# A change to a kernel

A Trainium2 kernel in Tile for eight cores. Each change is traced through the code before it is run; then its result is given, and at the end why.

## The inputs

From the reference program:

~~~python
D_MODEL = 1024
BATCH = 1
SEQ = 256
DEPTH = 2
DEC_BATCH = 1
DEC_SEQ = 1024
PAST_LEN = 128
HEAD_DIM = 64
D_MIX = D_MODEL
D_DIL = 3 * D_MIX // 8
D_NA = D_MIX // 4
D_CONV = D_MIX - D_DIL - D_NA
N_DIL_HEADS = D_DIL // HEAD_DIM
N_NA_HEADS = D_NA // HEAD_DIM
D_IN = 3 * D_MIX
CONV_WIDTH = 3
DIL_BRANCHES = ((128, 1), (512, 4), (2048, 16))
DIL_BLOCK = 128
GRID_W = 64
NA_ROWS = 8
NA_COLS = 16
NA_COL_BLOCK = 16
NA_KEY_COLS = 32
ROPE_THETA = 10000.0
D_FF = -(-8 * D_MODEL // (3 * 256)) * 256
RMS_EPS = 1e-6
kernel_name = 'hybrid_bidir_conv_dilated_natten_encoder'
_drawn_inputs = setup_float32
def setup_float32(seed: int = 0) -> dict:
    key = jax.random.key(0)
    ks = jax.random.split(key, 14)
    nrm = lambda k, shape, scale: jax.random.normal(k, shape, jnp.float32) * scale
    gain = lambda k: 1.0 + 0.05 * jax.random.normal(k, (DEPTH, D_MODEL), jnp.float32)
    return {
        'x_prompt': nrm(ks[0], (BATCH, SEQ, D_MODEL), 1.0),
        'x_sample': nrm(ks[1], (DEC_BATCH, DEC_SEQ, D_MODEL), 1.0),
        'g_pre_mix': gain(ks[2]),
        'w_in': nrm(ks[3], (DEPTH, D_MODEL, D_IN), D_MODEL ** -0.5),
        'conv_w': nrm(ks[4], (DEPTH, CONV_WIDTH, D_CONV), CONV_WIDTH ** -0.5),
        'rpb': nrm(ks[5], (DEPTH, N_NA_HEADS, 2 * NA_ROWS - 1, 2 * NA_COLS - 1), 0.2),
        'w_out': nrm(ks[6], (DEPTH, D_MIX, D_MODEL), D_MIX ** -0.5),
        'g_post_mix': gain(ks[7]),
        'g_pre_ffn': gain(ks[8]),
        'w_gate': nrm(ks[9], (DEPTH, D_MODEL, D_FF), D_MODEL ** -0.5),
        'w_up': nrm(ks[10], (DEPTH, D_MODEL, D_FF), D_MODEL ** -0.5),
        'w_down': nrm(ks[11], (DEPTH, D_FF, D_MODEL), D_FF ** -0.5),
        'g_post_ffn': gain(ks[12]),
    }
def setup_float32(seed=0):
    import zlib
    import numpy as np
    out = dict(_drawn_inputs(seed))
    spreads = {}
    factors = {}
    for name, (base, spread) in spreads.items():
        noise = np.random.default_rng([zlib.crc32(name.encode()), seed]).standard_normal(out[name].shape)
        drawn = base * np.exp(spread * noise) if base else spread * noise
        out[name] = __import__('jax').numpy.asarray(drawn.astype(out[name].dtype))
    for name, factor in factors.items():
        out[name] = (out[name] * factor).astype(out[name].dtype)
    return out
def setup_inputs():
    return {k: jnp.asarray(v).astype(jnp.bfloat16) for k, v in setup_float32(0).items()}
~~~

## The kernel

This version passes the check below.

~~~python
from contextlib import ExitStack
import numpy as np
import ml_dtypes
import concourse.bass as bass
from concourse import mybir
from concourse.bass import AP
from concourse.libnrt import PhysicalAddress, get_dma_mask_from_physical, logical_to_physical_core_id
BF = mybir.dt.bfloat16
F32 = mybir.dt.float32
ACTF = mybir.ActivationFunctionType
OP = mybir.AluOpType
ET = mybir.EngineType
NEG = -1e30
EPS = 1e-6
QUARTERS = 4
GROUPS = {"A": (0, 192), "B": (192, 128)}
NT = 320
NA_START = ((0, 0, 2, 3), (0, 1, 3, 3))
RPB_ROW = 2048
RPB_AT = 800
def input_shard_spec():
    tok = ("core_a", "core_b")
    return {
        "x_prompt": (None, tok, None),
        "x_sample": (None, tok, None),
        "rpb": (None, "hbm", None, None),
        "conv_w": (None, None, "hbm"),
        "w_gate": (None, None, "hbm"),
        "w_up": (None, None, "hbm"),
        "w_down": (None, "hbm", None),
    }
def _bf(a):
    return np.ascontiguousarray(np.asarray(a, np.float32).astype(ml_dtypes.bfloat16))
def _dil_mask(q, k):
    d = np.abs(q[:, None] - k[None, :])
    n = np.zeros(d.shape, np.int64)
    for w, r in ((128, 1), (512, 4), (2048, 16)):
        half = w // (2 * r)
        n += (d % r == 0) & (d <= half * r)
    return np.where(n > 0, 8.0 * np.log(np.maximum(n, 1)), NEG)
def _na_mask(q, k, rows):
    wr = min(8, rows)
    rs = np.clip(q // 64 - wr // 2, 0, rows - wr)
    cs = np.clip(q % 64 - 8, 0, 48)
    kr, kc = k // 64, k % 64
    ok = (kr[None] >= rs[:, None]) & (kr[None] < rs[:, None] + wr)
    ok &= (kc[None] >= cs[:, None]) & (kc[None] < cs[:, None] + 16)
    return np.where(ok, 0.0, NEG)
def _tables():
    ks, kp = np.arange(1024), np.arange(256)
    inv = 1.0 / (10000.0 ** (np.arange(0, 64, 2) / 64.0))
    md = np.zeros((4, 128, 2, 1024))
    mn = np.zeros((4, 128, 2, 640))
    mdp = np.zeros((4, 128, 256))
    mnp = np.zeros((4, 128, 256))
    cs = np.zeros((4, 128, 2, NT))
    for t in range(4):
        for i in range(2):
            q = 256 * t + 128 * i + np.arange(128)
            md[t, :, i] = _dil_mask(q, ks)
            mn[t, :, i] = _na_mask(q, 128 * NA_START[i][t] + np.arange(640), 16)
        q = 64 * t + np.arange(64)
        mdp[t] = np.tile(_dil_mask(q, kp), (2, 1))
        mnp[t] = np.tile(_na_mask(q, kp, 4), (2, 1))
        pos = np.concatenate([64 * t + np.arange(64), 256 * t + np.arange(256)])
        ang = pos[None, :] * inv[np.arange(128) % 32][:, None]
        cs[t, :, 0], cs[t, :, 1] = np.cos(ang), np.sin(ang)
    ident = np.eye(128)
    flip = np.zeros((128, 128))
    for m in range(128):
        flip[m, m - m % 64 + 63 - m % 64] = 1.0
    rot = np.zeros((128, 128))
    for m in range(128):
        if m % 64 < 32:
            rot[m + 32, m] = -1.0
        else:
            rot[m - 32, m] = 1.0
    return dict(
        md=_bf(md.reshape(4 * 128, 2048)), mn=_bf(mn.reshape(4 * 128, 1280)),
        mdp=_bf(mdp.reshape(4 * 128, 256)), mnp=_bf(mnp.reshape(4 * 128, 256)),
        cs=_bf(cs.reshape(4 * 128, 2 * NT)),
        cid=_bf(np.concatenate([ident, rot, flip], axis=1)),
        idf=np.ascontiguousarray(ident.astype(np.float32)),
    )
def _physical(arm, rank):
    chip = arm.logical - arm.logical % 8
    return logical_to_physical_core_id(chip + rank, arm.node_id_4 & 1, trn_type="TRN2")
def _engines(arm, ranks, per):
    free = {r: get_dma_mask_from_physical(arm.pa.phys, _physical(arm, r)) for r in ranks}
    taken, masks = 0, {}
    for r in sorted(ranks, key=lambda r: bin(free[r]).count("1")):
        mine = [e for e in range(16) if (free[r] & ~taken) >> e & 1][:per]
        assert len(mine) == per
        masks[r] = sum(1 << e for e in mine)
        taken |= masks[r]
    return masks
def kernel(tc, ins, outs):
    nc = tc.nc
    tabs = {k: nc.inline_tensor(v, name="tab_" + k) for k, v in _tables().items()}
    pid = nc.partition_id()
    f = pid % 2
    t = pid // 2
    es = ExitStack()
    cp = es.enter_context(tc.sbuf_pool(name="const", bufs=1))
    ap_ = es.enter_context(tc.sbuf_pool(name="acts", bufs=1))
    tp = es.enter_context(tc.sbuf_pool(name="tmp", bufs=2))
    ps = es.enter_context(tc.psum_pool(name="ps", bufs=2))
    def psum_mm(shape, dt=F32):
        return ps.tile(shape, dt, name="mm", tag="mm", bufs=3)
    def psum_sc(shape, dt=F32):
        return ps.tile(shape, dt, name="sc", tag="sc", bufs=2)
    misc = ps.tile([128, 512], F32, name="misc", bufs=1)
    BC = {"A": misc[:, 128:320], "B": misc[:, 320:448]}
    SUMS = {"A": misc[:, 448:450], "B": misc[:, 450:452]}
    n_o = [0]
    def psum_o():
        n_o[0] ^= 1
        return misc[:, 64 * n_o[0]:64 * n_o[0] + 64]
    xT = {g: ap_.tile([128, 8, GROUPS[g][1]], BF, name="xT" + g) for g in GROUPS}
    hT = {g: ap_.tile([128, 11, GROUPS[g][1]], BF, name="hT" + g) for g in GROUPS}
    hf = {g: hT[g][:].rearrange("p a b -> p (a b)") for g in GROUPS}
    xr = [(hf["A"][0:64, 0:1024], 64, "A", 0), (hf["A"][:, 1024:2048], 128, "A", 64),
          (hf["B"][:, 0:1024], 128, "B", 0)]
    cid = cp.tile([128, 384], BF, name="cid")
    nc.sync.dma_start(out=xr[1][0], in_=ins["x_sample"][0, 0:128, :])
    nc.sync.dma_start(out=xr[0][0], in_=ins["x_prompt"][0, :, :])
    nc.sync.dma_start(out=cid[:], in_=tabs["cid"][:, :])
    ident, rot, flip = cid[:, 0:128], cid[:, 128:256], cid[:, 256:384]
    vrow = cp.tile([128, 128], BF, name="vrow")
    nc.vector.memset(vrow[:], 0.0)
    rsb = tp.tile([4, RPB_ROW], BF, name="rsb", tag="sm", bufs=3)
    nc.vector.memset(rsb[:], 0.0)
    warm = cp.tile([128, 1], F32, name="warm")
    nc.vector.memset(warm[:], 0.0)
    nc.scalar.activation(warm[:], warm[:], ACTF.Exp)
    gnames = ["g_pre_mix", "g_post_mix", "g_pre_ffn", "g_post_ffn"]
    def load_gains(which):
        for gi in which:
            nc.sync.dma_start(
                out=vrow[gi * 16:(gi + 1) * 16, :],
                in_=ins[gnames[gi]][:, :].rearrange("l (k p) -> (l k) p", p=128))
    load_gains((0, 1, 2, 3))
    cwv = ins["conv_w"]
    nc.sync.dma_start(out=vrow[64:70, :], in_=cwv[:, :, 0:128].rearrange("l i c -> (l i) c"))
    nc.sync.dma_start(out=vrow[96:102, 0:64], in_=cwv[:, :, 128:192].rearrange("l i c -> (l i) c"))
    rp = nc.dram_tensor("rpb_pad", [4, RPB_ROW], BF)
    nc.sync.dma_start(
        out=rsb[:, RPB_AT:RPB_AT + 465],
        in_=ins["rpb"][:, :, :, :].rearrange("l h a b -> (l h) (a b)"))
    rflat = rp[:, :].flatten()
    onec = cp.tile([128, 2], BF, name="onec")
    nc.vector.memset(onec[:, 0:1], 1.0 / 1024)
    nc.vector.memset(onec[:, 1:2], 0.25 / 1024)
    onesf = cp.tile([128, 128], F32, name="onesf")
    nc.vector.memset(onesf[:], 1.0)
    mhalf = cp.tile([128, 3], F32, name="mhalf")
    nc.vector.memset(mhalf[:], -0.5)
    R = [cp.tile([128, w], BF, name="R%d" % i) for i, w in enumerate((12288, 11264, 11264, 8192))]
    WO = cp.tile([128, 4, 1024], BF, name="WO")
    def view(r, lo, k, c):
        return R[r][:, lo:lo + k * c].rearrange("p (k c) -> p k c", c=c)
    def win_views(r, rc, c):
        return dict(K=view(r, 0, 8, 384), V=view(r, 3072, 8, 320), Q=view(r, 5632, 8, 256),
                    C=view(rc, c, 8, 384), B=view(rc, c + 3072, 8, 192))
    WIN = [win_views(0, 0, 7680), win_views(3, 1, 0)]
    WG, WU, WD = view(1, 0, 8, 1408), view(2, 0, 8, 1408), view(0, 0, 11, 1024)
    flight = []
    def bulk(out, in_, cost):
        d = nc.sync.dma_start(out=out, in_=in_).ins
        total = 0.0
        for old, c in reversed(flight):
            total += c
            if total > 4.0:
                tc.add_manual_dep(
                    d, old.name,
                    mybir.DependencyInfo(mybir.DependencyClass.Sync, mybir.DependencyReason.DATA),
                    reason="bound the loads in flight")
                break
        flight.append((d, cost))
    def load_win(l, which):
        w = ins["w_in"][l].rearrange("(k p) c -> p k c", p=128)
        segs = dict(
            K=((0, 192, 384, 192), (192, 64, 128, 192), (256, 128, 1408, 128)),
            V=((0, 192, 768, 192), (192, 128, 1664, 128)),
            Q=((0, 128, 0, 192), (128, 128, 1152, 128)),
            C=((0, 128, 2304, 192), (128, 128, 2688, 192), (256, 64, 2432, 192), (320, 64, 2816, 192)),
            B=((0, 192, 1920, 192),),
        )
        for name in which:
            for to, width, off, stride in segs[name]:
                for k in (0, 4):
                    bulk(WIN[l][name][:, k:k + 4, to:to + width],
                         w[:, k:k + 4, bass.ds(f * stride + off, width)], width / 175)
    def load_wout(l):
        w = ins["w_out"][l]
        for dst, at, step, n in ((WO[:, 0, :], 0, 192, 128), (WO[:, 1, :], 384, 128, 128), (WO[:, 2, :], 640, 192, 128),
                                 (WO[0:64, 3, :], 128, 192, 64), (WO[64:128, 3, :], 768, 192, 64)):
            bulk(dst, w[bass.ds(f * step + at, n), :], n / 160)
    def load_cols(dst, w, l, half):
        c = slice(half * 704, half * 704 + 704)
        for k in range(8):
            bulk(dst[:, k, c], ins[w][l, k * 128:(k + 1) * 128, c], 0.5)
    def load_gate_up(l):
        for half in range(2):
            load_cols(WG, "w_gate", l, half)
            load_cols(WU, "w_up", l, half)
    def load_down(l):
        for k in range(11):
            bulk(WD[:, k, :], ins["w_down"][l, k * 128:(k + 1) * 128, :], 0.73)
    cs = cp.tile([128, 2, NT], BF, name="cs")
    load_win(0, "K")
    nc.sync.dma_start(out=xr[2][0], in_=ins["x_sample"][0, 128:256, :])
    nc.sync.dma_start(out=rp[:, :], in_=rsb[:])
    nc.sync.dma_start(
        out=cs[:], in_=tabs["cs"][bass.ds(t * 128, 128), :].rearrange("p (a n) -> p a n", a=2))
    idf = cp.tile([128, 128], F32, name="idf")
    nc.sync.dma_start(out=idf[:], in_=tabs["idf"][:, :])
    load_win(0, "VQC")
    md = cp.tile([128, 2, 1024], BF, name="md")
    mdp = cp.tile([128, 256], BF, name="mdp")
    mnp = cp.tile([128, 256], BF, name="mnp")
    nc.sync.dma_start(out=mdp[:], in_=tabs["mdp"][bass.ds(t * 128, 128), :])
    nc.sync.dma_start(out=mnp[:], in_=tabs["mnp"][bass.ds(t * 128, 128), :])
    nc.sync.dma_start(
        out=md[:], in_=tabs["md"][bass.ds(t * 128, 128), :].rearrange("p (a n) -> p a n", a=2))
    load_win(0, "B")
    Bs = cp.tile([128, 2, 2, 640], BF, name="Bs")
    Bp = cp.tile([128, 256], BF, name="Bp")
    E_, EP_ = 592, 160 + 93
    biasw = {}
    def toeplitz(dst, start, parts, dims):
        s = rflat[start - 63:start - 62]
        nc.sync.dma_start(
            out=dst, in_=AP(tensor=s.tensor, offset=s.offset, ap=[[1, parts], *dims]))
    KVS = ap_.tile([128, 8, 448], BF, name="KVS")
    spare = KVS[:].rearrange("p a b -> p (a b)")
    def load_bias(l):
        at = R[3][:] if l == 0 else spare
        WF = at[:, 0:2 * E_].rearrange("p (a b) -> p a b", a=2)
        WPF = at[:, 1184:1184 + EP_]
        mn = at[:, 1440:2720].rearrange("p (a b) -> p a b", a=2)
        c0 = 2 * l * RPB_ROW + RPB_AT + 7 * 31 + 15
        for rr in range(2):
            toeplitz(WF[rr * 64:(rr + 1) * 64, :, :], c0 - 62 - rr * 31 - 186, 64,
                     [[RPB_ROW, 2], [1, E_]])
        for h in range(2):
            toeplitz(WPF[h * 64:(h + 1) * 64, :], c0 + h * RPB_ROW - 93, 64, [[1, EP_]])
        nc.sync.dma_start(
            out=mn, in_=tabs["mn"][bass.ds(t * 128, 128), :].rearrange("p (a n) -> p a n", a=2))
        biasw[l] = (WF, WPF, mn)
    def bias_steps(l, eng):
        WF, WPF, mn = biasw[l]
        W = tp.tile([128, 2, E_], BF, name="Wt", tag="sm", bufs=3)
        WP = tp.tile([128, EP_], BF, name="WPt", bufs=1)
        for h in range(2):
            for a in (0, E_ // 2):
                p = psum_mm([128, E_ // 2])
                nc.tensor.matmul(p[:], lhsT=flip, rhs=WF[:, h, a:a + E_ // 2], start=True, stop=True)
                nc.scalar.activation(W[:, h, a:a + E_ // 2], p[:], ACTF.Copy, scale=8.0)
        p = psum_mm([128, EP_])
        nc.tensor.matmul(p[:], lhsT=flip, rhs=WPF, start=True, stop=True)
        nc.scalar.activation(WP[:], p[:], ACTF.Copy, scale=8.0)
        w = WP[:, bass.ds((3 - t) * 31, 160)]
        wap = AP(tensor=w.tensor, offset=w.offset, ap=[w.ap[0], [31, 4], [1, 64]],
                 runtime_checks=w.runtime_checks, dep_tracking_offset=WP[:, 0:1].offset)
        eng.tensor_tensor(
            Bp[:].rearrange("p (a b) -> p a b", b=64), wap,
            mnp[:].rearrange("p (a b) -> p a b", b=64), OP.add)
        at = (4 - 2 * ((pid + 4) // 6) - pid // 6, 3 - (pid + 4) // 6 - 2 * (pid // 6))
        for i in range(2):
            for h in range(2):
                w = W[:, h, bass.ds(at[i] * 62, 343)]
                wap = AP(tensor=w.tensor, offset=w.offset, ap=[w.ap[0], [31, 10], [1, 64]],
                         runtime_checks=w.runtime_checks, dep_tracking_offset=W[:, h, 0:1].offset)
                eng.tensor_tensor(
                    Bs[:, h, i, :].rearrange("p (a b) -> p a b", b=64), wap,
                    mn[:, i, :].rearrange("p (a b) -> p a b", b=64), OP.add)
    load_bias(0)
    def per_group(name, k):
        return {g: ap_.tile([128, k, GROUPS[g][1]], BF, name=name + g) for g in GROUPS}
    hn = per_group("hn", 8)
    yT = per_group("yT", 4)
    mo = per_group("mo", 8)
    mr1 = per_group("mr1", 8)
    mr2 = per_group("mr2", 8)
    QZ = {"S": ap_.tile([128, 2, 256], BF, name="QZS"), "P": ap_.tile([128, 2, 64], BF, name="QZP")}
    QN = {"S": ap_.tile([128, 2, 256], BF, name="QNS"), "P": ap_.tile([128, 2, 64], BF, name="QNP")}
    Q2 = {"S": ap_.tile([128, 256], BF, name="Q2S"), "P": ap_.tile([128, 64], BF, name="Q2P")}
    for q in (QZ, QN, Q2):
        for x in q.values():
            nc.vector.memset(x[:], 0.0)
    kv = {g: ap_.tile([128, 704], BF, name="kv" + g) for g in GROUPS}
    kP = ap_.tile([128, 3, 64], BF, name="kP")
    vP = ap_.tile([64, 320], BF, name="vP")
    NAW = ap_.tile([128, 2, 5, 256], BF, name="NAW")
    KP = ap_.tile([128, 4, 192], BF, name="KP")
    VP = ap_.tile([128, 2, 320], BF, name="VP")
    u = ap_.tile([128, 2, 324], BF, name="u")
    edge = ap_.tile([128, 3, 4], BF, name="edge")
    halo = ap_.tile([128, 2, 4], BF, name="halo")
    nc.vector.memset(u[:], 0.0)
    nc.vector.memset(edge[:], 0.0)
    def send(cc, sem, per, plan):
        for arm in tc.SwitchCoreId([ET.Pool], n=512):
            todo = plan(arm.logical % 8)
            masks = _engines(arm, [r for r, _ in todo], per)
            transfers = []
            for r, copies in todo:
                pa = PhysicalAddress.from_phys(_physical(arm, r))
                transfers.append(bass.RemoteDMATransfer(
                    dma_engine_mask=masks[r],
                    pieces=[([s_], [bass.Dst(d_, rid=pa.rid, pnc=pa.pnc, write_sem=sem.sem)])
                            for s_, d_ in copies]))
            cc.remote_dma_fused(transfers)
    def same_half(me):
        return [me % 2 + 2 * q for q in range(4)]
    def na_copies(g, block, r):
        return [(kv[g][:, 448:704], NAW[:, i, block - NA_START[i][r // 2], :])
                for i in range(2) if 0 <= block - NA_START[i][r // 2] < 5]
    def send_kv_a(cc, sem):
        def plan(me):
            q = me // 2
            return [(r, [(kv["A"][:, 0:448], KVS[:, 2 * q, :]), *na_copies("A", 2 * q, r), (kP[:], KP[:, q, :]),
                         (vP[:], VP[64 * (q % 2):64 * (q % 2) + 64, q // 2, :])]) for r in same_half(me)]
        send(cc, sem, 4, plan)
    def send_kv_b(cc, sem):
        def plan(me):
            b = 2 * (me // 2) + 1
            return [(r, [(kv["B"][:, 0:448], KVS[:, b, :]), *na_copies("B", b, r)]) for r in same_half(me)]
        send(cc, sem, 4, plan)
    def send_edges(cc, sem):
        def plan(me):
            q = me // 2
            return [((me + 2) % 8, [(edge[:, 1 if q < 3 else 2, :], halo[:, 0, :])]),
                    ((me - 2) % 8, [(edge[:, 0 if q > 0 else 2, :], halo[:, 1, :])])]
        send(cc, sem, 4, plan)
    def send_pair(cc, d, s, sem):
        send(cc, sem, 16, lambda me: [(me ^ 1, [(s, d)])])
    def inv_rms(dst, src, parts, n):
        e = tp.tile([128, 3], F32, name="rs")
        nc.vector.tensor_scalar(e[:parts, :n], src, EPS, None, OP.add)
        nc.gpsimd.tensor_tensor(dst, e[:parts, :n], mhalf[:parts, :n], OP.pow)
    def rstd_bcast(sq, g, half=False):
        n = GROUPS[g][1]
        tiles = [(a, min(128, n - a)) for a in range(0, n, 128)]
        ssp = SUMS[g]
        for ti, (a, w) in enumerate(tiles):
            for k in range(8):
                nc.tensor.matmul(ssp[:w, ti:ti + 1], lhsT=sq[:, k, a:a + w],
                                 rhs=onec[:, 1:2] if half else onec[:, 0:1],
                                 start=(k == 0), stop=(k == 7))
        r2 = tp.tile([128, 3], F32, name="r2")
        for ti, (a, w) in enumerate(tiles):
            inv_rms(r2[:w, ti:ti + 1], ssp[:w, ti:ti + 1], w, 1)
        dg = tp.tile([128, 2, 128], F32, name="dg")
        bc = BC[g]
        for ti, (a, w) in enumerate(tiles):
            nc.vector.tensor_scalar(dg[:w, ti, :w], idf[:w, :w], r2[:w, ti:ti + 1], None, OP.mult)
            nc.tensor.matmul(bc[:, a:a + w], lhsT=onesf[:w, :], rhs=dg[:w, ti, :w], start=True, stop=True)
        return bc
    def prenorm(gi, l, g):
        n = GROUPS[g][1]
        sq = tp.tile([128, 8, n], BF, name="sq", tag="sm", bufs=3)
        for h in range(2):
            nc.scalar.activation(sq[:, 4 * h:4 * h + 4, :], xT[g][:, 4 * h:4 * h + 4, :], ACTF.Square)
        bc = rstd_bcast(sq, g)
        for k in range(8):
            nc.vector.scalar_tensor_tensor(hn[g][:, k, :], xT[g][:, k, :], gcol(gi, l, k), bc, OP.mult, OP.mult)
    def postnorm(mr, gi, l, g, half):
        n = GROUPS[g][1]
        m = tp.tile([128, 8, n], BF, name="m", tag="sm", bufs=3)
        sq = tp.tile([128, 8, n], BF, name="sq", tag="sm", bufs=3)
        for h in range(2):
            sl = slice(4 * h, 4 * h + 4)
            nc.vector.tensor_tensor(m[:, sl, :], mo[g][:, sl, :], mr[:, sl, :], OP.add)
            nc.scalar.activation(sq[:, sl, :], m[:, sl, :], ACTF.Square)
        bc = rstd_bcast(sq, g, half)
        for h in range(2):
            sl = slice(4 * h, 4 * h + 4)
            for k in range(4 * h, 4 * h + 4):
                nc.vector.scalar_tensor_tensor(
                    m[:, k, :], m[:, k, :], ghalf(gi, l, k) if half else gcol(gi, l, k), bc, OP.mult, OP.mult)
            nc.vector.tensor_tensor(xT[g][:, sl, :], xT[g][:, sl, :], m[:, sl, :], OP.add)
    vps = psum_mm([128, 128], BF)
    nc.tensor.transpose(vps[:], vrow[:], ident)
    vec = cp.tile([128, 128], F32, name="vec")
    nc.vector.tensor_copy(vec[:], vps[:])
    vech = cp.tile([128, 128], F32, name="vech")
    nc.vector.tensor_scalar(vech[:], vec[:], 0.5, None, OP.mult)
    def gcol(gi, l, k):
        return vec[:, gi * 16 + l * 8 + k:gi * 16 + l * 8 + k + 1]
    def ghalf(gi, l, k):
        return vech[:, gi * 16 + l * 8 + k:gi * 16 + l * 8 + k + 1]
    x0s = tp.tile([128, 3], F32, name="x0s", bufs=1)
    x0r = tp.tile([128, 3], F32, name="x0r", bufs=1)
    def first_norm(b):
        x, rows, g, c = xr[b]
        junk = tp.tile([128, 1024], BF, name="junk", tag="pr", bufs=3)
        nc.scalar.activation(junk[:rows, :], x, ACTF.Square, scale=1.0 / 32, accum_out=x0s[:rows, b:b + 1])
        inv_rms(x0r[:rows, b:b + 1], x0s[:rows, b:b + 1], rows, 1)
        xn = tp.tile([128, 1024], BF, name="xn", tag="pr", bufs=3)
        nc.vector.tensor_scalar(xn[:rows, :], x, x0r[:rows, b:b + 1], None, OP.mult)
        pt = psum_mm([128, 8, 128], BF)
        for k in range(8):
            nc.tensor.transpose(pt[:, k, :rows], xn[:rows, k * 128:(k + 1) * 128], ident[:rows, :rows])
        nc.vector.tensor_tensor(
            hn[g][:, :, c:c + rows], pt[:, :, :rows],
            vec[:, 0:8].unsqueeze(2).to_broadcast([128, 8, rows]), OP.mult)
    def first_residual(b):
        x, rows, g, c = xr[b]
        pr_ = psum_mm([128, 8, 128], BF)
        for k in range(8):
            nc.tensor.transpose(pr_[:, k, :rows], x[:, k * 128:(k + 1) * 128], ident[:rows, :rows])
        nc.scalar.copy(xT[g][:, :, c:c + rows], pr_[:, :, :rows])
    cdiag = cp.tile([128, 6, 128], BF, name="cdiag")
    cdiag2 = cp.tile([64, 6, 64], BF, name="cdiag2")
    def conv_diags():
        for j in range(6):
            nc.vector.tensor_scalar(cdiag[:, j, :], ident, vec[:, 64 + j:65 + j], None, OP.mult)
            nc.vector.tensor_scalar(cdiag2[:, j, :], ident[0:64, 0:64], vec[0:64, 96 + j:97 + j], None, OP.mult)
    cur = [0]
    def proj(wn, a, b, g):
        n = GROUPS[g][1]
        wt = WIN[cur[0]][wn]
        p = psum_mm([128, n])
        for k in range(8):
            nc.tensor.matmul(p[:b - a, :], lhsT=wt[:, k, a:b], rhs=hn[g][:, k, :],
                             start=(k == 0), stop=(k == 7))
        return p
    def rope(p, g, dsts):
        c0, n = GROUPS[g]
        kb = tp.tile([128, n], BF, name="kb" + g)
        nc.scalar.copy(kb[:], p[:])
        rp_ = psum_mm([128, n])
        nc.tensor.matmul(rp_[:], lhsT=rot, rhs=kb[:], start=True, stop=True)
        t1 = tp.tile([128, n], BF, name="t1" + g)
        t2 = tp.tile([128, n], BF, name="t2" + g)
        nc.vector.tensor_tensor(t1[:], kb[:], cs[:, 0, c0:c0 + n], OP.mult)
        nc.vector.tensor_tensor(t2[:], rp_[:], cs[:, 1, c0:c0 + n], OP.mult)
        for d, a, b, c, e in dsts:
            nc.vector.tensor_tensor(d, t1[a:b, c:e], t2[a:b, c:e], OP.add)
    COLS = {"A": (("P", 0, 64, 0), ("S", 64, 192, 0)), "B": (("S", 0, 128, 128),)}
    def k_dsts(g, i, a=0, b=128):
        return [((kP[a:b, i, :] if q == "P" else kv[g][a:b, i * 128:(i + 1) * 128]), a, b, c, e)
                for q, c, e, _ in COLS[g]]
    def q_cols(tiles, g, *idx):
        return [(tiles[q], c, e, q0) for q, c, e, q0 in COLS[g]]
    def in_k(g):
        rope(proj("K", 0, 128, g), g, k_dsts(g, 0))
        rope(proj("K", 128, 256, g), g, k_dsts(g, 1) + [
            (q[0:64, q0:q0 + e - c], 64, 128, c, e) for q, c, e, q0 in q_cols(Q2, g)])
        p = proj("K", 256, 384, g)
        for q, c, e, _ in COLS[g]:
            nc.scalar.copy(kP[:, 2, :] if q == "P" else kv[g][:, 448:576], p[:, c:e])
    def in_v(g):
        for q, c, e, _ in COLS[g]:
            w = e - c
            p = psum_mm([128, 320])
            for k in range(8):
                nc.tensor.matmul(p[:w, :], lhsT=hn[g][:, k, c:e], rhs=WIN[cur[0]]["V"][:, k, :],
                                 start=(k == 0), stop=(k == 7))
            if q == "P":
                nc.scalar.copy(vP[:], p[:w, :])
            else:
                nc.scalar.copy(kv[g][:, 256:448], p[:w, 0:192])
                nc.scalar.copy(kv[g][:, 576:704], p[:w, 192:320])
    def in_q(g):
        d = []
        for q, c, e, q0 in q_cols(QZ, g):
            w = e - c
            d += [(q[0:64, 0, q0:q0 + w], 0, 64, c, e), (q[64:128, 1, q0:q0 + w], 64, 128, c, e)]
        rope(proj("Q", 0, 128, g), g, d)
        p = proj("Q", 128, 256, g)
        for q, c, e, q0 in q_cols(QN, g):
            nc.scalar.copy(q[0:64, 0, q0:q0 + e - c], p[0:64, c:e])
            nc.scalar.copy(q[64:128, 1, q0:q0 + e - c], p[64:128, c:e])
    UCOL = {"A": ((0, 64, 1), (64, 192, 67)), "B": ((0, 128, 195),)}
    def in_c(g):
        n = GROUPS[g][1]
        c1 = tp.tile([128, n], BF, name="c1" + g, tag="kb" + g)
        nc.scalar.copy(c1[:], proj("C", 0, 128, g)[:])
        p = proj("C", 128, 256, g)
        for c, e, to in UCOL[g]:
            nc.vector.tensor_tensor(u[:, 0, to:to + e - c], c1[:, c:e], p[:, c:e], OP.mult)
        p = proj("C", 256, 384, g)
        c2 = tp.tile([64, n], BF, name="c2" + g)
        h2 = tp.tile([64, n], BF, name="h2" + g)
        nc.scalar.copy(c2[:], p[0:64, :])
        nc.scalar.copy(h2[:], p[64:128, :])
        for c, e, to in UCOL[g]:
            nc.vector.tensor_tensor(u[0:64, 1, to:to + e - c], c2[:, c:e], h2[:, c:e], OP.mult)
    def edges():
        for side, cols in ((0, (1, 67)), (1, (64, 322))):
            for si, col in enumerate(cols):
                nc.vector.tensor_copy(edge[:, side, 2 * si:2 * si + 2], u[:, :, col])
    def conv_halo():
        for side, cols in ((0, (0, 66)), (1, (65, 323))):
            for si, col in enumerate(cols):
                nc.vector.tensor_copy(u[:, :, col], halo[:, side, 2 * si:2 * si + 2])
    def conv_out(l):
        for wi, (a, b, dg) in enumerate(((0, 128, cdiag), (128, 192, cdiag2))):
            m = b - a
            bb = tp.tile([128, NT], BF, name="bb")
            for g in GROUPS:
                c0, n = GROUPS[g]
                nc.scalar.copy(bb[:m, c0:c0 + n], proj("B", a, b, g)[:m, :])
            cv = psum_mm([128, 322])
            for j in range(3):
                nc.tensor.matmul(cv[:m, :], lhsT=dg[:m, 3 * l + j, :], rhs=u[:m, wi, j:j + 322],
                                 start=(j == 0), stop=(j == 2))
            for g in GROUPS:
                for c, e, to in UCOL[g]:
                    d = yT[g][:, 2, c:e] if wi == 0 else yT[g][64:128, 3, c:e]
                    c0 = GROUPS[g][0]
                    nc.vector.tensor_tensor(d, bb[:m, c0 + c:c0 + e], cv[:m, to - 1:to - 1 + e - c], OP.mult)
    def softmax(sc, mask, rows, nk):
        sm = tp.tile([128, 1024], F32, name="sm", tag="sm", bufs=3)
        mx = tp.tile([128, 1], F32, name="mx", bufs=4)
        nc.vector.tensor_tensor_reduce(sm[:rows, :nk], sc, mask, -0.125, 3e38, OP.add, OP.min, mx[:rows, :])
        pr = tp.tile([128, 1024], BF, name="pr", bufs=3)
        rsum = tp.tile([128, 1], F32, name="rsum", bufs=4)
        nc.scalar.activation(pr[:rows, :nk], sm[:rows, :nk], ACTF.Exp, bias=mx[:rows, :], scale=-1.0,
                             accum_out=rsum[:rows, :])
        rinv = tp.tile([128, 1], F32, name="rinv", bufs=4)
        nc.vector.reciprocal(rinv[:rows, :], rsum[:rows, :])
        return pr, rinv
    ysbs = {}
    def attn_S(i, which):
        if i not in ysbs:
            ysbs[i] = tp.tile([128, 320], BF, name="ysb")
        ysb = ysbs[i]
        units = (
            (QZ["S"], 0, 0, 0, md[:, i, :]), (QZ["S"], 1, 0, 64, md[:, i, :]), (Q2["S"], None, 1, 128, md[:, i, :]),
            (QN["S"], 0, None, 192, Bs[:, 0, i, :]), (QN["S"], 1, None, 256, Bs[:, 1, i, :]),
        )
        for un in which:
            q, h, grp, voff, mask = units[un]
            lq = q[:, i * 128:(i + 1) * 128] if h is None else q[:, h, i * 128:(i + 1) * 128]
            if grp is None:
                nb, split = 5, 3
                keys = lambda b, e: NAW[:, i, b:e, 0:128]
                vals = lambda b: NAW[:, i, b, voff - 64:voff]
            else:
                nb, split = 8, 5
                keys = lambda b, e: KVS[:, b:e, grp * 128:(grp + 1) * 128]
                vals = lambda b: KVS[:, b, 256 + voff:320 + voff]
            nk = nb * 128
            sc = psum_sc([128, 1024])
            for b in range(0, nb, 4):
                e = min(nb, b + 4)
                nc.tensor.matmul(sc[:, b * 128:e * 128], lhsT=lq, rhs=keys(b, e), start=True, stop=True)
            pr, rinv = softmax(sc[:, 0:nk], mask, 128, nk)
            pt = psum_mm([128, 8, 128], BF)
            for kb in range(nb):
                nc.tensor.transpose(pt[:, kb, :], pr[:, kb * 128:(kb + 1) * 128], ident)
            pT = tp.tile([128, 8, 128], BF, name="pT")
            nc.scalar.copy(pT[:, 0:split, :], pt[:, 0:split, :])
            nc.vector.tensor_copy(pT[:, split:nb, :], pt[:, split:nb, :])
            o = psum_o()
            for kb in range(nb):
                nc.tensor.matmul(o, lhsT=pT[:, kb, :], rhs=vals(kb), start=(kb == 0), stop=(kb == nb - 1))
            nc.vector.tensor_scalar(ysb[:, voff:voff + 64], o, rinv[:], None, OP.mult)
        if 4 not in which:
            return
        del ysbs[i]
        yt = psum_mm([128, 3, 128], BF)
        nc.tensor.transpose(yt[:, 0, :], ysb[:, 0:128], ident)
        nc.tensor.transpose(yt[:, 1, :], ysb[:, 192:320], ident)
        nc.tensor.transpose(yt[0:64, 2, :], ysb[:, 128:192], ident)
        g, c = ("A", 64) if i == 0 else ("B", 0)
        nc.scalar.copy(yT[g][:, 0:2, c:c + 128], yt[:, 0:2, :])
        nc.scalar.copy(yT[g][0:64, 3, c:c + 128], yt[0:64, 2, :])
    def attn_P(which):
        units = (
            (QZ["P"][:].rearrange("p a b -> p (a b)"), 128, 0, 0, mdp, 0),
            (Q2["P"][:], 64, 1, 128, mdp, 3),
            (QN["P"][:].rearrange("p a b -> p (a b)"), 128, 2, 192, Bp, 1),
        )
        for un in which:
            lq, rows, grp, voff, mask, drow = units[un]
            sc = psum_sc([128, 1024])[:, 0:256]
            nc.tensor.matmul(sc[:rows, :], lhsT=lq, rhs=KP[:, :, grp * 64:grp * 64 + 64], start=True, stop=True)
            pr, rinv = softmax(sc[:rows, :], mask[:rows, :], rows, 256)
            pt = psum_mm([128, 2, 128], BF)
            for kb in range(2):
                nc.tensor.transpose(pt[:, kb, :rows], pr[:rows, kb * 128:(kb + 1) * 128], ident[:rows, :rows])
            pT = tp.tile([128, 2, 128], BF, name="pTP")
            nc.scalar.copy(pT[:, :, :rows], pt[:, :, :rows])
            o = psum_mm([128, 128])
            for kb in range(2):
                nc.tensor.matmul(o[:rows, :rows], lhsT=pT[:, kb, :rows], rhs=VP[:, kb, voff:voff + rows],
                                 start=(kb == 0), stop=(kb == 1))
            y = tp.tile([128, 128], BF, name="yP")
            nc.vector.tensor_scalar(y[:rows, :rows], o[:rows, :rows], rinv[:rows, :], None, OP.mult)
            yt = psum_mm([128, 128], BF)
            nc.tensor.transpose(yt[:rows, :rows], y[:rows, :rows], ident[:rows, :rows])
            nc.scalar.copy(yT["A"][0:64, drow, 0:64], yt[0:64, 0:64])
            if rows == 128:
                nc.scalar.copy(yT["A"][64:128, drow, 0:64], yt[64:128, 64:128])
    def out_proj(g):
        n = GROUPS[g][1]
        for m in range(8):
            p = psum_mm([128, n])
            for ki, k in enumerate((2, 0, 1, 3)):
                nc.tensor.matmul(p[:], lhsT=WO[:, k, m * 128:(m + 1) * 128], rhs=yT[g][:, k, :],
                                 start=(ki == 0), stop=(ki == 3))
            nc.scalar.copy(mo[g][:, m, :], p[:])
    def gate_up(g, js):
        n = GROUPS[g][1]
        for j in js:
            p = psum_sc([128, 2, 512])
            for a, w in ((0, WG), (1, WU)):
                for k in range(8):
                    nc.tensor.matmul(p[:, a, :n], lhsT=w[:, k, j * 128:(j + 1) * 128],
                                     rhs=hn[g][:, k, :], start=(k == 0), stop=(k == 7))
            tht = tp.tile([128, 2, 192], F32, name="tht")[:, :, 0:n]
            th, tt = tht[:, 0, :], tht[:, 1, :]
            nc.scalar.activation(th, p[:, 0, :n], ACTF.Tanh, scale=0.5)
            nc.vector.scalar_tensor_tensor(tt, th, 1.0, p[:, 0, :n], OP.add, OP.mult)
            nc.vector.tensor_tensor(hT[g][:, j, :], tt, p[:, 1, :n], OP.mult)
    def down(g):
        n = GROUPS[g][1]
        for m in range(8):
            p = psum_mm([128, n])
            for j in range(11):
                nc.tensor.matmul(p[:], lhsT=WD[:, j, m * 128:(m + 1) * 128], rhs=hT[g][:, j, :],
                                 start=(j == 0), stop=(j == 10))
            nc.scalar.copy(mo[g][:, m, :], p[:])
    oblk = [spare[:rows, b * 1024:(b + 1) * 1024] for b, (_, rows, _, _) in enumerate(xr)]
    gout = [WO[0:64].rearrange("p a b -> p (a b)"), R[3][:, 0:4096], R[3][:, 4096:8192]]
    def out_block(b):
        _, rows, g, c = xr[b]
        for h in range(2):
            pt = psum_mm([128, 4, 128], BF)
            for k in range(4):
                nc.tensor.transpose(pt[:rows, k, :], xT[g][:, 4 * h + k, c:c + rows], ident)
            (nc.scalar.copy if h else nc.vector.tensor_copy)(
                oblk[b][:rows, h * 512:(h + 1) * 512], pt[:rows, :, :].rearrange("p a b -> p (a b)"))
    def out_send(cc, blocks, sem):
        for arm in tc.SwitchCoreId([ET.Pool], n=512):
            me = arm.logical % 8
            ph = _physical(arm, 0)
            pa = PhysicalAddress.from_phys(ph)
            free = get_dma_mask_from_physical(arm.pa.phys, ph)
            mine = [e for e in range(16) if free >> e & 1][:8]
            h, q = 512 * (me % 2), me // 2
            cc.remote_dma_fused([bass.RemoteDMATransfer(
                dma_engine_mask=sum(1 << e for e in mine),
                pieces=[([oblk[b][:, h:h + 512]],
                         [bass.Dst(gout[b][:, q * 1024 + h:q * 1024 + h + 512], rid=pa.rid, pnc=pa.pnc,
                                   write_sem=sem.sem)]) for b in blocks])])
            if me == 0:
                cc.wait_inc(sem, 64, acquire=[gout[b] for b in blocks])
    def store(b):
        src = gout[b].rearrange("p (s d) -> p s d", s=4)
        if b == 0:
            nc.sync.dma_start(out=outs[0][0].rearrange("(s p) d -> p s d", p=64), in_=src)
        else:
            dst = outs[1][0].rearrange("(s b p) d -> p s b d", p=128, b=2)
            nc.sync.dma_start(out=dst[:, :, b - 1, :], in_=src)
    GB = [list(range(8))]
    chip = dict(replica_groups=GB)
    def mix(l, cc, tail):
        sm = list(cc.sems)
        cur[0] = l
        if l == 0:
            first_norm(1)
            first_norm(0)
        in_k("A")
        in_v("A")
        if l == 0:
            first_norm(2)
        send_kv_a(cc, sm[0])
        in_q("A")
        tail()
        in_k("B")
        in_v("B")
        send_kv_b(cc, sm[1])
        in_c("A")
        in_c("B")
        edges()
        send_edges(cc, sm[2])
        if l == 0:
            conv_diags()
            for b in range(3):
                first_residual(b)
        in_q("B")
        cc.wait_inc(sm[0], 16, acquire=[KVS[:], NAW[:], KP[:], VP[:]])
        attn_P((0, 1))
        cc.wait_inc(sm[1], 16, acquire=[KVS[:], NAW[:]])
        attn_S(0, (0, 1, 2))
        if l == 0:
            bias_steps(0, nc.vector)
        attn_P((2,))
        attn_S(0, (3, 4))
        cc.wait_inc(sm[2], 8, acquire=[halo[:]])
        conv_halo()
        conv_out(l)
        attn_S(1, (0, 1, 2))
        out_proj("A")
        send_pair(cc, mr1["A"][:], mo["A"][:], sm[3])
        attn_S(1, (3, 4))
        cc.wait_inc(sm[3], 16, acquire=[mr1["A"][:]], expected_ns=2500)
        postnorm(mr1["A"], 1, l, "A", False)
        prenorm(2, l, "A")
        out_proj("B")
        send_pair(cc, mr1["B"][:], mo["B"][:], sm[4])
    mixbuf = [KVS[:], NAW[:], KP[:], VP[:], halo[:], mr1["A"][:], mr1["B"][:]]
    ffnbuf = [mr2["A"][:], mr2["B"][:]]
    load_wout(0)
    load_gate_up(0)
    with tc.collective(**chip, shared_outs=mixbuf + ffnbuf, sems=7) as cc:
        mix(0, cc, lambda: None)
        load_down(0)
        load_win(1, "KVQ")
        load_bias(1)
        load_wout(1)
        gate_up("A", range(11))
        cc.wait_inc(cc.sems[4], 16, acquire=[mr1["B"][:]], expected_ns=2500)
        postnorm(mr1["B"], 1, 0, "B", False)
        prenorm(2, 0, "B")
        down("A")
        send_pair(cc, mr2["A"][:], mo["A"][:], cc.sems[5])
        gate_up("B", range(11))
        load_win(1, "CB")
        for half in range(2):
            load_cols(WU, "w_up", 1, half)
        cc.wait_inc(cc.sems[5], 16, acquire=[mr2["A"][:]], expected_ns=2500)
        postnorm(mr2["A"], 3, 0, "A", True)
        prenorm(0, 1, "A")
        down("B")
        bias_steps(1, nc.vector)
        load_down(1)
        send_pair(cc, mr2["B"][:], mo["B"][:], cc.sems[6])
        cc.wait_inc(cc.sems[6], 16, acquire=[mr2["B"][:]], expected_ns=2500)
    def tail():
        postnorm(mr2["B"], 3, 0, "B", True)
        prenorm(0, 1, "B")
    with tc.collective(**chip, shared_outs=mixbuf, sems=5) as cc:
        mix(1, cc, tail)
        for half in range(2):
            load_cols(WG, "w_gate", 1, half)
        cc.wait_inc(cc.sems[4], 16, acquire=[mr1["B"][:]], expected_ns=2500)
    with tc.collective(**chip, shared_outs=ffnbuf + [R[3][:], WO[:]], sems=4) as cc:
        gate_up("A", range(11))
        postnorm(mr1["B"], 1, 1, "B", False)
        prenorm(2, 1, "B")
        down("A")
        send_pair(cc, mr2["A"][:], mo["A"][:], cc.sems[0])
        gate_up("B", range(11))
        cc.wait_inc(cc.sems[0], 16, acquire=[mr2["A"][:]], expected_ns=2500)
        postnorm(mr2["A"], 3, 1, "A", True)
        out_block(0)
        out_block(1)
        down("B")
        out_send(cc, (0, 1), cc.sems[1])
        send_pair(cc, mr2["B"][:], mo["B"][:], cc.sems[2])
        cc.wait_inc(cc.sems[2], 16, acquire=[mr2["B"][:]], expected_ns=2500)
        with tc.If(pid == 0):
            store(0)
            store(1)
        postnorm(mr2["B"], 3, 1, "B", True)
        out_block(2)
        out_send(cc, (2,), cc.sems[3])
    with tc.If(pid == 0):
        store(2)
    es.close()
~~~

## The check

Each version is built for the chip and then run in the instruction-level simulator with its race detector on. The run must end, and the outputs must be finite and agree with the reference within bounds. A version can fail by a data race, a semaphore race, a deadlock, NaN or inf, wrong values, a read of memory that it has not written, or a refusal by the build. The simulator fills memory that was never written with NaN and refuses most reads of bytes that still belong to an earlier tile. Tile gives a tile its slot at its first write; tiles of one tag take their slots in the order in which the code first writes them, while other ready work may be reordered; a deadlock over slots is found when the kernel is built.

## Change 1, to the kernel above

~~~diff
--- before.py
+++ after.py
@@ -155,22 +155,28 @@
     nc.vector.memset(onesf[:], 1.0)
     mhalf = cp.tile([128, 3], F32, name="mhalf")
     nc.vector.memset(mhalf[:], -0.5)
-    R = [cp.tile([128, w], BF, name="R%d" % i) for i, w in enumerate((12288, 11264, 11264, 8192))]
+    R = [cp.tile([128, w], BF, name="R%d" % i) for i, w in enumerate((12800, 11264, 11264, 9216))]
     WO = cp.tile([128, 4, 1024], BF, name="WO")
     def view(r, lo, k, c):
         return R[r][:, lo:lo + k * c].rearrange("p (k c) -> p k c", c=c)
-    def win_views(r, rc, c):
-        return dict(K=view(r, 0, 8, 384), V=view(r, 3072, 8, 320), Q=view(r, 5632, 8, 256),
-                    C=view(rc, c, 8, 384), B=view(rc, c + 3072, 8, 192))
-    WIN = [win_views(0, 0, 7680), win_views(3, 1, 0)]
+    def win_views(r, rc, c, rb, b):
+        return dict(Kd=view(r, 0, 8, 256), Kn=view(r, 2048, 8, 128), Vd=view(r, 3072, 8, 256), Vn=view(r, 5120, 8, 128),
+                    Qd=view(r, 6144, 8, 256), Qn=view(r, 8192, 8, 128),
+                    C=view(rc, c, 8, 256), H=view(rc, c + 2048, 8, 192), B=view(rb, b, 8, 256))
+    WIN = [win_views(0, 0, 9216, 3, 2720), win_views(3, 1, 0, 1, 3584)]
     WG, WU, WD = view(1, 0, 8, 1408), view(2, 0, 8, 1408), view(0, 0, 11, 1024)
-    flight = []
+    flight, hold = [], []
     def bulk(out, in_, cost):
         d = nc.sync.dma_start(out=out, in_=in_).ins
+        if hold:
+            tc.add_manual_dep(
+                d, hold.pop().name,
+                mybir.DependencyInfo(mybir.DependencyClass.Sync, mybir.DependencyReason.DATA),
+                reason="keep the queues free for the exchange")
         total = 0.0
         for old, c in reversed(flight):
             total += c
-            if total > 4.0:
+            if total > 3.2:
                 tc.add_manual_dep(
                     d, old.name,
                     mybir.DependencyInfo(mybir.DependencyClass.Sync, mybir.DependencyReason.DATA),
@@ -179,18 +185,13 @@
         flight.append((d, cost))
     def load_win(l, which):
         w = ins["w_in"][l].rearrange("(k p) c -> p k c", p=128)
-        segs = dict(
-            K=((0, 192, 384, 192), (192, 64, 128, 192), (256, 128, 1408, 128)),
-            V=((0, 192, 768, 192), (192, 128, 1664, 128)),
-            Q=((0, 128, 0, 192), (128, 128, 1152, 128)),
-            C=((0, 128, 2304, 192), (128, 128, 2688, 192), (256, 64, 2432, 192), (320, 64, 2816, 192)),
-            B=((0, 192, 1920, 192),),
-        )
-        for name in which:
-            for to, width, off, stride in segs[name]:
-                for k in (0, 4):
-                    bulk(WIN[l][name][:, k:k + 4, to:to + width],
-                         w[:, k:k + 4, bass.ds(f * stride + off, width)], width / 175)
+        segs = dict(Qd=(0, 192, 256), Kd=(384, 192, 256), Vd=(768, 192, 256), Qn=(1152, 128, 128), Kn=(1408, 128, 128),
+                    Vn=(1664, 128, 128), B=(1920, 192, 256), C=(2304, 192, 256), H=(2688, 192, 192))
+        for name in which.split():
+            off, stride, width = segs[name]
+            for k in (0, 4):
+                bulk(WIN[l][name][:, k:k + 4, :],
+                     w[:, k:k + 4, bass.ds(f * stride + off, width)], 1.1 if width == 192 else 0.73)
     def load_wout(l):
         w = ins["w_out"][l]
         for dst, at, step, n in ((WO[:, 0, :], 0, 192, 128), (WO[:, 1, :], 384, 128, 128), (WO[:, 2, :], 640, 192, 128),
@@ -208,14 +209,14 @@
         for k in range(11):
             bulk(WD[:, k, :], ins["w_down"][l, k * 128:(k + 1) * 128, :], 0.73)
     cs = cp.tile([128, 2, NT], BF, name="cs")
-    load_win(0, "K")
+    load_win(0, "Kd Qd Kn")
     nc.sync.dma_start(out=xr[2][0], in_=ins["x_sample"][0, 128:256, :])
     nc.sync.dma_start(out=rp[:, :], in_=rsb[:])
     nc.sync.dma_start(
         out=cs[:], in_=tabs["cs"][bass.ds(t * 128, 128), :].rearrange("p (a n) -> p a n", a=2))
     idf = cp.tile([128, 128], F32, name="idf")
     nc.sync.dma_start(out=idf[:], in_=tabs["idf"][:, :])
-    load_win(0, "VQC")
+    load_win(0, "Vd Vn Qn C H")
     md = cp.tile([128, 2, 1024], BF, name="md")
     mdp = cp.tile([128, 256], BF, name="mdp")
     mnp = cp.tile([128, 256], BF, name="mnp")
@@ -362,25 +363,37 @@
         n = GROUPS[g][1]
         sq = tp.tile([128, 8, n], BF, name="sq", tag="sm", bufs=3)
         for h in range(2):
-            nc.scalar.activation(sq[:, 4 * h:4 * h + 4, :], xT[g][:, 4 * h:4 * h + 4, :], ACTF.Square)
+            sl = slice(4 * h, 4 * h + 4)
+            if h:
+                nc.vector.tensor_tensor(sq[:, sl, :], xT[g][:, sl, :], xT[g][:, sl, :], OP.mult)
+            else:
+                nc.scalar.activation(sq[:, sl, :], xT[g][:, sl, :], ACTF.Square)
         bc = rstd_bcast(sq, g)
         for k in range(8):
-            nc.vector.scalar_tensor_tensor(hn[g][:, k, :], xT[g][:, k, :], gcol(gi, l, k), bc, OP.mult, OP.mult)
+            nc.scalar.activation(hn[g][:, k, :], xT[g][:, k, :], ACTF.Copy, scale=gcol(gi, l, k))
+        for h in range(2):
+            sl = slice(4 * h, 4 * h + 4)
+            nc.vector.tensor_tensor(hn[g][:, sl, :], hn[g][:, sl, :],
+                                    bc.unsqueeze(1).to_broadcast([128, 4, n]), OP.mult)
     def postnorm(mr, gi, l, g, half):
         n = GROUPS[g][1]
         m = tp.tile([128, 8, n], BF, name="m", tag="sm", bufs=3)
         sq = tp.tile([128, 8, n], BF, name="sq", tag="sm", bufs=3)
         for h in range(2):
             sl = slice(4 * h, 4 * h + 4)
-            nc.vector.tensor_tensor(m[:, sl, :], mo[g][:, sl, :], mr[:, sl, :], OP.add)
-            nc.scalar.activation(sq[:, sl, :], m[:, sl, :], ACTF.Square)
+            first = nc.vector.tensor_tensor(m[:, sl, :], mo[g][:, sl, :], mr[:, sl, :], OP.add)
+            if h:
+                nc.vector.tensor_tensor(sq[:, sl, :], m[:, sl, :], m[:, sl, :], OP.mult)
+            else:
+                nc.scalar.activation(sq[:, sl, :], m[:, sl, :], ACTF.Square)
         bc = rstd_bcast(sq, g, half)
+        for k in range(8):
+            nc.scalar.activation(m[:, k, :], m[:, k, :], ACTF.Copy, scale=ghalf(gi, l, k) if half else gcol(gi, l, k))
         for h in range(2):
             sl = slice(4 * h, 4 * h + 4)
-            for k in range(4 * h, 4 * h + 4):
-                nc.vector.scalar_tensor_tensor(
-                    m[:, k, :], m[:, k, :], ghalf(gi, l, k) if half else gcol(gi, l, k), bc, OP.mult, OP.mult)
+            nc.vector.tensor_tensor(m[:, sl, :], m[:, sl, :], bc.unsqueeze(1).to_broadcast([128, 4, n]), OP.mult)
             nc.vector.tensor_tensor(xT[g][:, sl, :], xT[g][:, sl, :], m[:, sl, :], OP.add)
+        return first
     vps = psum_mm([128, 128], BF)
     nc.tensor.transpose(vps[:], vrow[:], ident)
     vec = cp.tile([128, 128], F32, name="vec")
@@ -419,13 +432,16 @@
             nc.vector.tensor_scalar(cdiag[:, j, :], ident, vec[:, 64 + j:65 + j], None, OP.mult)
             nc.vector.tensor_scalar(cdiag2[:, j, :], ident[0:64, 0:64], vec[0:64, 96 + j:97 + j], None, OP.mult)
     cur = [0]
-    def proj(wn, a, b, g):
+    def proj(parts, g):
         n = GROUPS[g][1]
-        wt = WIN[cur[0]][wn]
         p = psum_mm([128, n])
-        for k in range(8):
-            nc.tensor.matmul(p[:b - a, :], lhsT=wt[:, k, a:b], rhs=hn[g][:, k, :],
-                             start=(k == 0), stop=(k == 7))
+        at = 0
+        for wn, a, b in parts:
+            wt = WIN[cur[0]][wn]
+            for k in range(8):
+                nc.tensor.matmul(p[at:at + b - a, :], lhsT=wt[:, k, a:b], rhs=hn[g][:, k, :],
+                                 start=(k == 0), stop=(k == 7))
+            at += b - a
         return p
     def rope(p, g, dsts):
         c0, n = GROUPS[g]
@@ -446,19 +462,20 @@
     def q_cols(tiles, g, *idx):
         return [(tiles[q], c, e, q0) for q, c, e, q0 in COLS[g]]
     def in_k(g):
-        rope(proj("K", 0, 128, g), g, k_dsts(g, 0))
-        rope(proj("K", 128, 256, g), g, k_dsts(g, 1) + [
+        rope(proj([("Kd", 0, 128)], g), g, k_dsts(g, 0))
+        rope(proj([("Kd", 128, 192), ("Qd", 128, 192)], g), g, k_dsts(g, 1) + [
             (q[0:64, q0:q0 + e - c], 64, 128, c, e) for q, c, e, q0 in q_cols(Q2, g)])
-        p = proj("K", 256, 384, g)
+        p = proj([("Kn", 0, 128)], g)
         for q, c, e, _ in COLS[g]:
             nc.scalar.copy(kP[:, 2, :] if q == "P" else kv[g][:, 448:576], p[:, c:e])
     def in_v(g):
         for q, c, e, _ in COLS[g]:
             w = e - c
             p = psum_mm([128, 320])
-            for k in range(8):
-                nc.tensor.matmul(p[:w, :], lhsT=hn[g][:, k, c:e], rhs=WIN[cur[0]]["V"][:, k, :],
-                                 start=(k == 0), stop=(k == 7))
+            for wn, at, m in (("Vd", 0, 192), ("Vn", 192, 128)):
+                for k in range(8):
+                    nc.tensor.matmul(p[:w, at:at + m], lhsT=hn[g][:, k, c:e], rhs=WIN[cur[0]][wn][:, k, 0:m],
+                                     start=(k == 0), stop=(k == 7))
             if q == "P":
                 nc.scalar.copy(vP[:], p[:w, :])
             else:
@@ -469,8 +486,8 @@
         for q, c, e, q0 in q_cols(QZ, g):
             w = e - c
             d += [(q[0:64, 0, q0:q0 + w], 0, 64, c, e), (q[64:128, 1, q0:q0 + w], 64, 128, c, e)]
-        rope(proj("Q", 0, 128, g), g, d)
-        p = proj("Q", 128, 256, g)
+        rope(proj([("Qd", 0, 128)], g), g, d)
+        p = proj([("Qn", 0, 128)], g)
         for q, c, e, q0 in q_cols(QN, g):
             nc.scalar.copy(q[0:64, 0, q0:q0 + e - c], p[0:64, c:e])
             nc.scalar.copy(q[64:128, 1, q0:q0 + e - c], p[64:128, c:e])
@@ -478,11 +495,11 @@
     def in_c(g):
         n = GROUPS[g][1]
         c1 = tp.tile([128, n], BF, name="c1" + g, tag="kb" + g)
-        nc.scalar.copy(c1[:], proj("C", 0, 128, g)[:])
-        p = proj("C", 128, 256, g)
+        nc.scalar.copy(c1[:], proj([("C", 0, 128)], g)[:])
+        p = proj([("H", 0, 128)], g)
         for c, e, to in UCOL[g]:
             nc.vector.tensor_tensor(u[:, 0, to:to + e - c], c1[:, c:e], p[:, c:e], OP.mult)
-        p = proj("C", 256, 384, g)
+        p = proj([("C", 128, 192), ("H", 128, 192)], g)
         c2 = tp.tile([64, n], BF, name="c2" + g)
         h2 = tp.tile([64, n], BF, name="h2" + g)
         nc.scalar.copy(c2[:], p[0:64, :])
@@ -503,7 +520,7 @@
             bb = tp.tile([128, NT], BF, name="bb")
             for g in GROUPS:
                 c0, n = GROUPS[g]
-                nc.scalar.copy(bb[:m, c0:c0 + n], proj("B", a, b, g)[:m, :])
+                nc.scalar.copy(bb[:m, c0:c0 + n], proj([("B", a, b)], g)[:m, :])
             cv = psum_mm([128, 322])
             for j in range(3):
                 nc.tensor.matmul(cv[:m, :], lhsT=dg[:m, 3 * l + j, :], rhs=u[:m, wi, j:j + 322],
@@ -691,28 +708,29 @@
         attn_S(0, (0, 1, 2))
         if l == 0:
             bias_steps(0, nc.vector)
+        cc.wait_inc(sm[2], 8, acquire=[halo[:]], expected_ns=6000)
+        conv_halo()
+        conv_out(l)
         attn_P((2,))
         attn_S(0, (3, 4))
-        cc.wait_inc(sm[2], 8, acquire=[halo[:]])
-        conv_halo()
-        conv_out(l)
-        attn_S(1, (0, 1, 2))
         out_proj("A")
+        attn_S(1, (0, 1))
         send_pair(cc, mr1["A"][:], mo["A"][:], sm[3])
-        attn_S(1, (3, 4))
+        attn_S(1, (2, 3, 4))
         cc.wait_inc(sm[3], 16, acquire=[mr1["A"][:]], expected_ns=2500)
-        postnorm(mr1["A"], 1, l, "A", False)
+        arrived = postnorm(mr1["A"], 1, l, "A", False)
         prenorm(2, l, "A")
         out_proj("B")
         send_pair(cc, mr1["B"][:], mo["B"][:], sm[4])
+        return arrived
     mixbuf = [KVS[:], NAW[:], KP[:], VP[:], halo[:], mr1["A"][:], mr1["B"][:]]
     ffnbuf = [mr2["A"][:], mr2["B"][:]]
     load_wout(0)
     load_gate_up(0)
     with tc.collective(**chip, shared_outs=mixbuf + ffnbuf, sems=7) as cc:
-        mix(0, cc, lambda: None)
+        hold.append(mix(0, cc, lambda: None).ins)
         load_down(0)
-        load_win(1, "KVQ")
+        load_win(1, "Kd Qd Kn Vd Vn Qn")
         load_bias(1)
         load_wout(1)
         gate_up("A", range(11))
@@ -722,7 +740,7 @@
         down("A")
         send_pair(cc, mr2["A"][:], mo["A"][:], cc.sems[5])
         gate_up("B", range(11))
-        load_win(1, "CB")
+        load_win(1, "C H B")
         for half in range(2):
             load_cols(WU, "w_up", 1, half)
         cc.wait_inc(cc.sems[5], 16, acquire=[mr2["A"][:]], expected_ns=2500)
@@ -750,9 +768,9 @@
         gate_up("B", range(11))
         cc.wait_inc(cc.sems[0], 16, acquire=[mr2["A"][:]], expected_ns=2500)
         postnorm(mr2["A"], 3, 1, "A", True)
+        down("B")
         out_block(0)
         out_block(1)
-        down("B")
         out_send(cc, (0, 1), cc.sems[1])
         send_pair(cc, mr2["B"][:], mo["B"][:], cc.sems[2])
         cc.wait_inc(cc.sems[2], 16, acquire=[mr2["B"][:]], expected_ns=2500)
~~~

### Trace

1. Hunks in order.
 - `R` widths become 12800 and 9216. `win_views` gets Kd, Kn, Vd, Vn, Qd, Qn, C, H and B.
 - `bulk` gains `hold`, and its bound drops to 3.2.
 - `load_win` does one segment per name. Its callers pass space-separated names.
 - `prenorm` and `postnorm`: half of the squares go to VectorE, the gain to ScalarE, and `bc` is broadcast over 4 blocks. `postnorm` returns `first`.
 - `proj` takes parts, and `in_k`, `in_v`, `in_q`, `in_c` and `conv_out` follow it.
 - `mix`: the halo wait and conv move up, `out_proj("A")` precedes `attn_S(1, ...)`, and `arrived` is returned.
 - End: `down("B")` moves before `out_block(0)` and `out_block(1)`.

2. Space, in bytes per partition.
 - `R`: 12800+11264+11264+9216 = 44544 elements = 89088, which is 3072 more than before.
 - Rest of const: cid 768, vrow 256, warm/onec/mhalf 20, onesf 512, WO 8192, cs 1280, idf 512, md 4096, mdp and mnp 1024, Bs 5120, Bp 512, vec and vech 1024, cdiag and cdiag2 2304. Const total 114708.
 - acts: xT 5120, hT 7040, KVS 7168, hn 5120, yT 2560, mo/mr1/mr2 15360, QZ/QN/Q2 3200, kv 2816, kP 384, vP 640, NAW 5120, KP 1536, VP 1280, u 1296, edge and halo 40. Total 58680.
 - tmp: sm 3×4096, WPt 506, rs and r2 48, dg 2048, x0s and x0r 24, pr 3×2048, kb 1280, t1/t2 2560, c2/h2 2560, bb 1280, mx/rsum/rinv 48, ysb 1280, pT 4096, pTP 1024, yP 512, tht 3072. Total 38770.
 - The sum is 212158. Rounding small tiles to 32 bytes adds about 578, giving 212736.
 - The Trainium skill's SBUF page gives 224 KiB less 16 KiB of descriptor scratch, about 208 KiB = 212992. It fits with roughly 256 bytes left. A small hidden reservation of the builder cannot be seen, so this stays the tightest point.

3. Do the new views overlap?
 - Layer 0 in `R[0]`: Kd 0–2048, Kn –3072, Vd –5120, Vn –6144, Qd –8192, Qn –9216, C 9216–11264, H 11264–12800. This ends exactly at the width.
 - B sits in `R[3]` at 2720–4768. `load_bias(0)` uses `R[3]` up to `at[:, 1440:2720]`, so the two abut.
 - Layer 1: Kd to Qn in `R[3]` 0–9216; C, H and B in `R[1]` at 0, 2048 and 3584–5632, inside 11264.
 - No two live views share a byte.

4. Are the reused regions free in time?
 - `load_win(1, "Kd Qd Kn Vd Vn Qn")` overwrites layer 0's B and the bias staging. Both are read inside `mix(0)`, earlier in the code, so Tile records the WAR.
 - `load_win(1, "C H B")` overwrites `WG` after `gate_up("B", range(11))`. The layer-1 `WG` load follows `mix(1)`. `load_down(0)` covers `R[0]` 0–11264 after `mix(0)`.
 - `R[3]` as a shared output opens with the third collective, after all readers of `WIN[1]`.

5. Source columns, at f = 1. Kd 576–832, Vd 960–1216, Qd 192–448, B 2112–2368, C 2496–2752, H 2880–3072: all within 3072. The wider loads bring columns 192–255 that no matmul names. Kd 128:192 joined to Qd 128:192 equals the old K columns 128:256. C 128:192 (2432) joined to H 128:192 (2816) equals the old C columns 256:384. Same data as before.

6. `proj` with two parts writes `p[0:64]`, then `p[64:128]`, each with `start=(k == 0)`. Does the second start clear the first? The Trainium skill's PSUM page confines a clear to the bank times the quadrants written. These are quadrants 0–1 and 2–3, and the first group has finished by then anyway. Partition 64 is a legal column tile.

7. `in_v` writes `p[:w, 0:192]`, then `p[:w, 192:320]`, in one bank. The second start clears bits in shared quadrants, but the first group's eight matmuls precede it and its data is kept. Sums are intact. Vd uses `[:, k, 0:m]` with m = 192 and Vn uses 128, which matches the copies at 0:192 and 192:320.

8. Norm operands.
 - `ACTF.Copy` with `scale=gcol(...)` is a [128,1] fp32 pointer. The activation computes scale*in, and pointer scales are an operand form of the engine.
 - `tensor_tensor` on VectorE has one SBUF input and `bc` from PSUM, so only one PSUM tensor input. `unsqueeze(1).to_broadcast([128, 4, n])` makes a zero-step middle dimension. In-place uses match element for element.
 - Value: `hn` is now rounded to bf16 after x*g and again after bc, and `m` likewise. One extra rounding of about 2^-9 relative is small for a bf16 kernel.
 - Does scaling `m` in place destroy what `sq` reads? The squares are earlier in code and `sq` feeds `bc`, so the WAR is tracked.

9. `sm` tag order: `m` and `sq` in `postnorm`, then `sq` in `prenorm`, as before. `softmax` and `bias_steps` take turns in code order, and each of their tiles is released by readers needing no later `sm` tile; `postnorm` holds `m` while it writes `sq`, which the tag's three slots allow. No slot cycle appears.

10. `hold`. `first` ends as the h=1 addition, and `.ins` is taken as for the DMA. The first later `bulk`, the first `load_down(0)` piece, waits for it. Could that addition need a load queued behind it? It needs `mo["A"]` and `mr1["A"]`. Those need `WO`, the layer-0 windows and the bias, all issued earlier on SP, and the remote sends, which come from Pool. No cycle. `hold.pop()` empties the list. Layer 1's return value is unused.

11. Bound 3.2: each dependency points to an earlier DMA, and the largest single cost is 1.1. It only throttles.

12. `mix` order.
 - `cc.wait_inc(sm[2], 8, acquire=[halo[:]], expected_ns=6000)` comes earlier, but `send_edges` precedes it on every core and peers' sends need nothing later. Two arrivals of 4 make 8. `conv_halo` still follows the wait.
 - `out_proj("A")` reads `yT["A"]` rows 0, 1, 2 and 3. `attn_P((2,))`, `attn_S(0, (3, 4))` and `conv_out` all precede it.
 - `out_proj("B")` follows `attn_S(1, (2, 3, 4))`, whose unit 4 writes `yT["B"]`. The dictionary `ysbs[1]` survives between the two calls.

13. `misc` holds `psum_o`, `SUMS` and `BC`. Could a `SUMS` start clear an open `o` group? In code order `attn_S(1, ...)` ends before `postnorm`, so groups are closed one after another. All three are slices of the one tile `misc`, in one bank, and Tile keeps the matmuls into it in code order on the TensorE queue. The printed lines also show no new adjacency: attention unit 4 still comes just ahead of `postnorm(mr1["A"], ...)`.

14. End: `down("B")` reads `hT["B"]` and writes `mo["B"]`. `out_block(0)` and `out_block(1)` read `xT["A"]`, which is final after `postnorm(mr2["A"], 3, 1, ...)`, and write `oblk` before `out_send`. The orders are independent and the `mm` tag simply rotates.

15. Weighing: no race, stale read or wrong column was found. The riskiest new access is layer 0's B in `R[3]` at 2720, closed by `at[:, 1440:2720]` ending there and by `conv_out` preceding `load_win(1, ...)`. The remaining doubt is the roughly 256-byte SBUF margin, which would show as a build refusal. The forecast is a pass.

Verdict before the run: it passes the check (chance of passing: 80 in 100).

### Result

The version passed the check.

## Why change 1 passed

A near version was refused by the build:

~~~text
ValueError: Not enough space for pool "tmp" with 38.3125 kb per partition, max_allocated=0 in MemoryType.SB. There was 34.40625 kb per partition left
Pool allocated at kernel.py:129
~~~

From that version to this one:

~~~diff
--- before.py
+++ after.py
@@ -156,13 +156,13 @@
     mhalf = cp.tile([128, 3], F32, name="mhalf")
     nc.vector.memset(mhalf[:], -0.5)
-    R = [cp.tile([128, w], BF, name="R%d" % i) for i, w in enumerate((14848, 11264, 11264, 9216))]
+    R = [cp.tile([128, w], BF, name="R%d" % i) for i, w in enumerate((12800, 11264, 11264, 9216))]
     WO = cp.tile([128, 4, 1024], BF, name="WO")
     def view(r, lo, k, c):
         return R[r][:, lo:lo + k * c].rearrange("p (k c) -> p k c", c=c)
-    def win_views(r, rc, c):
+    def win_views(r, rc, c, rb, b):
         return dict(Kd=view(r, 0, 8, 256), Kn=view(r, 2048, 8, 128), Vd=view(r, 3072, 8, 256), Vn=view(r, 5120, 8, 128),
                     Qd=view(r, 6144, 8, 256), Qn=view(r, 8192, 8, 128),
-                    C=view(rc, c, 8, 256), H=view(rc, c + 2048, 8, 192), B=view(rc, c + 3584, 8, 256))
-    WIN = [win_views(0, 0, 9216), win_views(3, 1, 0)]
+                    C=view(rc, c, 8, 256), H=view(rc, c + 2048, 8, 192), B=view(rb, b, 8, 256))
+    WIN = [win_views(0, 0, 9216, 3, 2720), win_views(3, 1, 0, 1, 3584)]
     WG, WU, WD = view(1, 0, 8, 1408), view(2, 0, 8, 1408), view(0, 0, 11, 1024)
     flight, hold = [], []
~~~

The place where this could most easily have broken is SBUF space. In the near version `B=view(rc, c + 3584, 8, 256)` with `c` = 9216 puts layer 0's B at 12800 to 14848 of `R[0]`, so `R` needs width 14848. The message reports "tmp" needing 38.3125 KiB (39232 bytes) with 34.40625 KiB (35232 bytes) left, a shortage of 4000 bytes.

The lines that differ move that B into `R[3]` with `win_views(0, 0, 9216, 3, 2720)` and cut `R[0]` to 12800. That frees 2048 bf16 elements, 4096 bytes per partition, so 39328 bytes are left and the pool fits by 96. The rule comes from the message: the pool's whole padded demand must fit in what the earlier pools leave.

The new place is sound. `load_bias(0)` stages up to `at[:, 1440:2720]`, B takes 2720 to 4768, and `R[3]` is 9216 wide. Both are read inside `mix(0, ...)` before `load_win(1, "Kd Qd Kn Vd Vn Qn")` overwrites them, and Tile orders that write after the reads. Layer 1's B sits at 3584 to 5632 of `R[1]`, after H ends at 3584 and within 11264.

The trace in hindsight. Step 2 decided it, with step 3 for the views. Step 2 is wrong in one figure: "roughly 256 bytes left" is 96. Its padded tile total, 212736, holds: 114784 const, 58720 acts, 39232 tmp, the last matching the message exactly. The const and acts totals and the message together put the limit at 173504 + 35232 + 4096 = 212832, which is 160 bytes under the 212992 taken from the rounded 208 KiB; what uses the 160 is not printed. The pass settles the doubt over a hidden reservation for this build. Step 13's order in `misc`, where one bank holds all three uses, showed no fault in the simulator in this build, and the chip is not run.

To carry over. When a change widens buffers in a nearly full SBUF, add up every pool with its slot padding in bytes and treat 208 KiB as approximate. When a view moves into another buffer to save space, check its range against whatever is staged there and that both are read before the next load.
